# A change to a kernel

A Trainium2 kernel in raw Bass. Each change is traced through the code before it is run; then its result is given, and at the end why.

## The inputs

From the reference program:

~~~python
D_MODEL = 1024
BATCH = 1
SEQ = 512
DEPTH = 2
GRID_W = 64
CTX_LEN = 256
HEAD_DIM = 64
NA_HEADS = 6
NA_DIM = NA_HEADS * HEAD_DIM
NA_ROWS = 8
NA_COLS = 16
NA_QBLOCK = 16
NA_KSPAN = 32
HG_HEADS = 6
HG_DK = 64
HG_DV = 64
HG_DIM = HG_HEADS * HG_DV
HG_CHUNK = 64
CONV_DIM = 256
CONV_WIDTH = 3
MIX_DIM = NA_DIM + HG_DIM + CONV_DIM
N_EXPERTS = 16
EXPERT_DIM = 512
EC_CAPACITY_FACTOR = 2
ROPE_BASE = 10000.0
NORM_EPS = 1e-6
N_MOD = 6
N_A_LAYERS = DEPTH // 2
N_B_LAYERS = DEPTH - N_A_LAYERS
A_HEADS = D_MODEL // (2 * HEAD_DIM)
A_VDIM = 2 * HEAD_DIM
A_QK_WIDTH = A_HEADS * 2 * HEAD_DIM
A_V_WIDTH = A_HEADS * A_VDIM
B_HEADS = D_MODEL // HEAD_DIM
B_WIDTH = B_HEADS * HEAD_DIM
FFN_HIDDEN = 256 * ((8 * D_MODEL // 3 + 255) // 256)
BLOCK_Q = 128
NUM_BUCKETS = 32
MAX_DISTANCE = 128
N_MOD_2 = 9
EPS = 1e-6
_drawn_inputs = setup_inputs
def setup_inputs(seed=0):
    out = dict(first_inputs(seed))
    for name, value in second_inputs(seed + 1).items():
        if name != "x":
            out[name + "_2"] = value
    return out
def setup_inputs(seed=0):
    import zlib
    import numpy as np
    out = dict(_drawn_inputs(seed))
    spreads = {}
    factors = {'na_q_norm': 8.0,
     'na_k_norm': 8.0,
     'na_rpb': 6.395,
     'hg_norm': 3.269,
     'norm_g_2': 7.381,
     'a_lambda_2': 37.638,
     'a_subln_g_2': 25.517,
     'kv_ada_b_2': 7.976,
     'kv_norm_g_2': 8.0,
     'final_g_2': 8.079}
    for name, (base, spread) in spreads.items():
        noise = np.random.default_rng([zlib.crc32(name.encode()), seed]).standard_normal(out[name].shape)
        drawn = base * np.exp(spread * noise) if base else spread * noise
        out[name] = jnp.asarray(drawn.astype(out[name].dtype))
    for name, factor in factors.items():
        out[name] = (out[name] * factor).astype(out[name].dtype)
    return out
~~~

## The kernel

This version passes the check below. Parts that the changes do not touch are left out, as marked.

~~~python
from contextlib import ExitStack
import numpy as np
import concourse.bass as bass
from concourse import mybir
F32 = mybir.dt.float32
I32 = mybir.dt.int32
U32 = mybir.dt.uint32
F32R = mybir.dt.float32r
ALU = mybir.AluOpType
ACT = mybir.ActivationFunctionType
AX = mybir.AxisListType.X
P = 128
# ... lines 13 to 15 left out
NTOK = NLAT + NCTX
DEPTH = 2
NA_HEADS, DH = 6, 64
HEADS_PER_TILE = P // DH
NA_TILES = NA_HEADS // HEADS_PER_TILE
GRID_W, NA_ROWS, NA_COLS = 64, 8, 16
RPB_R, RPB_C = 2 * NA_ROWS - 1, 2 * NA_COLS - 1
RPB_HEAD = RPB_R * RPB_C
RPB_PAD = 48
RPB_ROW = RPB_HEAD + 2 * RPB_PAD
CHUNK = 128
N_EXP, EXP_DIM = 16, 512
CAP_LAT, CAP_CTX = 2 * NLAT // N_EXP, 2 * NCTX // N_EXP
N_MOD1, N_MOD2 = 6, 9
FFN = 2816
FT = FFN // P
FT_TILES = -(-FT // KT)
A_HEADS, B_HEADS = 8, 16
N_BUCKETS, MAX_DIST = 32, 128
# ... lines 35 to 41 left out
PT = {}
# ... lines 43 to 45 left out
T_Q, T_K, T_HQ, T_F, T_G = PT[Q0], PT[K0], PT[HQ0], PT[FF0], PT[G0]
N_PT = len(PT)
TT = NTOK // P
NA_DIM = NA_HEADS * DH
def param_columns():
    at, col = {}, 0
# ... lines 52 to 54 left out
        ("final_g", 8), ("subln", 1), ("fgate_b", 1), ("rel", 8), ("lam", 4), ("router", 256), ("fgate_w", 128),
    ]:
        at[name] = col
        col += n
    return at, col
PCOL, N_PARAM = param_columns()
# ... lines 61 to 67 stand in the diff
CCOL, N_CONST = const_columns()
def constants():
    c = np.zeros((P, N_CONST), np.float32)
    put = lambda name, a: c[: a.shape[0], CCOL[name]:CCOL[name] + a.shape[1]].__setitem__(slice(None), a)
    i = np.arange(P)
    put("ident", np.eye(P, dtype=np.float32))
# ... lines 74 to 76 left out
    for dst in range(P):
        b, o = dst // 16 % 4, dst % 16
        base = dst - dst % DH
        src, sign = {0: (16 + o, -1.0), 1: (o, 1.0), 2: (48 + o, -1.0), 3: (32 + o, 1.0)}[b]
        rot[base + src, dst] = sign
    put("rot", rot)
    put("iota", np.broadcast_to(np.arange(NLAT, dtype=np.float32), (P, NLAT)))
    put("ctx0", np.where(i < 32, 0, NLAT).astype(np.float32)[:, None])
    qc = i % GRID_W
    start = np.clip(qc - NA_COLS // 2, 0, GRID_W - NA_COLS)
    kc = np.arange(GRID_W)
    ok = (kc[None] >= start[:, None]) & (kc[None] < start[:, None] + NA_COLS)
# ... lines 89 to 100 stand in the diff
    t = np.arange(NLAT)
    inv = (np.float32(10000.0) ** (-np.arange(16, dtype=np.float32) / np.float32(16))).astype(np.float32)
    ar = (t // GRID_W).astype(np.float32)[:, None] * inv
    ac = (t % GRID_W).astype(np.float32)[:, None] * inv
    ang = np.concatenate([ar, ar, ac, ac], 1).astype(np.float32).T
    ang = np.concatenate([ang, ang], 0)
    return np.concatenate([np.cos(ang), np.sin(ang)], 1).astype(np.float32)
REL_W = 3 * P
def bucket_onehot():
    rel = 2 * P - 1 - np.arange(REL_W)
    n = np.maximum(rel, 0)
    half = N_BUCKETS // 2
# ... lines 113 to 142 left out
        self.sem = ctx.enter_context(nc.semaphore(name))
        self.count = 0
    def reserve(self, n):
        base = self.count
        self.count += n
        return base
def build(nc, wtile, wmod, conds, params, consts, rope, onehot, rpb, x_in, out, dbg=None, dbg_name="X", upto=99, limit=10 ** 9):
    with ExitStack() as ctx:
# ... lines 151 to 156 left out
        X = sb_split("X", KT * NTOK)
# ... lines 158 to 162 left out
        modc = sb("modc", 2 * 72 + 36)
        modn = sb("modn", 2 * 72)
        mods, cur = (modc, modn), [0]
        coef = sb("coef", 64)
        spare = sb("spare", 2048)
        lbc = sb("lbc", 24)
        tiny = sb("tiny", 32)
        small = sb_split("small", 2048)
# ... lines 171 to 173 left out
        psum = ctx.enter_context(nc.psum_tensor("psum", [P, 8 * 512], F32))
        bank = [psum[:, 512 * i:512 * i + 512] for i in range(8)]
        rpb_rows = nc.dram_tensor("rpb_rows", (DEPTH * NA_HEADS, GRID_W, RPB_ROW), F32, kind="Internal").ap()
# ... lines 177 to 182 left out
        sig = lambda name: Signal(ctx, nc, name)
# ... lines 184 to 189 left out
        act_step, dve_step = sig("act_step"), sig("dve_step")
        part_ready, part_used = sig("part_ready"), sig("part_used")
        sums_ready = sig("sums_ready")
        gate_ready = sig("gate_ready")
        scores_ready, scores_read, ctx_scaled = sig("scores_ready"), sig("scores_read"), sig("ctx_scaled")
        max_ready, exp_ready, probs_ready = sig("max_ready"), sig("exp_ready"), sig("probs_ready")
        probsT_ready, probsT_copied = sig("probsT_ready"), sig("probsT_copied")
        out_ready, out_copied = sig("out_ready"), sig("out_copied")
# ... lines 198 to 200 left out
        state_ready = sig("state_ready")
# ... lines 202 to 211 left out
        mod_used, cond_loaded, cond_ready, cond_saved = sig("mod_used"), sig("cond_loaded"), sig("cond_ready"), sig("cond_saved")
        params_in, x_in_loaded, rpb_spread = sig("params_in"), sig("x_in_loaded"), sig("rpb_spread")
        tile_normed, tile_high = sig("tile_normed"), sig("tile_high")
        square_ready, square_added, squares_summed = sig("square_ready"), sig("square_added"), sig("squares_summed")
        norm_ready, root_ready = sig("norm_ready"), sig("root_ready")
        kv_saved, kv_loaded = sig("kv_saved"), sig("kv_loaded")
# ... lines 218 to 225 stand in the diff
        Xv = X[:, :].rearrange("p (k t) -> p k t", k=KT)
        Hv = H[:, 0:KT * NTOK].rearrange("p (k t) -> p k t", k=KT)
        pt = lambda i, a=0, b=NTOK: PB[:, i * NTOK + a:i * NTOK + b]
        pr = lambda name, i=0, n=1: par[:, PCOL[name] + i:PCOL[name] + i + n]
        cn = lambda name, a, b: con[:, CCOL[name] + a:CCOL[name] + b]
        ident = cn("ident", 0, P)
        ones = cn("ones", 0, P)
# ... lines 233 to 248 left out
        def stage(flowing=False, **programs):
            start = {e: s.count for e, s in done.items()}
            for name, program in programs.items():
                def body(eng, name=name, program=program):
                    for other, s in done.items():
                        if not flowing and other != name and start[other] > seen[name].get(other, 0):
                            eng.wait_ge(s.sem, start[other])
                            seen[name][other] = start[other]
                    program(eng)
                    eng.drain().then_inc(done[name].sem, 1)
                {"tensor": block.tensor, "scalar": block.scalar, "vector": block.vector,
                 "gpsimd": block.gpsimd}[name](body)
                done[name].reserve(1)
        def chain(eng, s, ins):
            ins.then_inc(s.sem, 1)
            s.reserve(1)
            eng.wait_ge(s.sem, s.count)
        V = lambda eng, ins: chain(eng, dve_step, ins)
        A = lambda eng, ins: chain(eng, act_step, ins)
# ... lines 268 to 314 left out
            def apply(self, eng, step):
                n, nb = len(self.jobs), len(self.buffers)
                for i, (tile, which, col, width) in enumerate(self.jobs):
                    if i * self.steps // n == step:
                        if i == 0 and self.ready:
                            eng.wait_ge(cond_loaded.sem, self.ready)
                        eng.wait_ge(mod_in[i % nb].sem, self.base[i % nb] + 16 * (i // nb + 1))
                        crows = self.crows[0:2] if width == 2 else self.crows[-1:]
                        condition(eng, i, self.b_used, self.buffers[i % nb], lambda w: mod_col(which, w, col), crows, junk)
# ... lines 324 to 376 left out
        def token_parts(with_ctx):
            return [(0, NLAT, 0)] + ([(NLAT, NTOK, 1)] if with_ctx else [])
        part = lambda T, base, stride: (lambda k, a, b: T[:, base + k * stride + a:base + k * stride + b])
# ... lines 380 to 417 left out
            def poo(self, eng):
                for k, w in self.adds:
                    eng.wait_ge(square_ready.sem, self.b_ready + self.place[k, w] + 1)
                    if k > 1:
                        eng.wait_ge(square_added.sem, self.b_added + self.added[k - 1, w] + 1)
                    before = self.square(0, w) if k == 1 else self.total[w]
                    now, out = self.square(k, w), self.total[w]
                    if len(now.shape) == 3:
                        out = out.rearrange("p (x t) -> p x t", x=2)
                        before = before if k == 1 else out
                    nc.gpsimd.tensor_tensor(out, before, now, ALU.add).then_inc(square_added.sem, 1)
# ... lines 429 to 439 left out
        def norm_modulate(weight, shift, scale, with_ctx, squares, split=None, temp=None, saved=None, weights=None, flowing=True):
# ... lines 441 to 491 left out
            def poo(eng):
                if squares is not None:
                    squares.poo(eng)
# ... lines 495 to 539 left out
        def project(name, first, n, src, dest, with_ctx, scale=1.0, weights=None, normed=None, beside=None, form=None):
# ... lines 541 to 630 left out
        def residual(name, src, gate, with_ctx, parts_at, loaded_x=None):
# ... lines 632 to 745 left out
        def attention(units, S, ET, stats, sc_sets, finish_bank=7):
# ... lines 747 to 892 left out
        def load_tables(l):
            def sca(eng):
                eng.dma_start(H[:, 0:2 * NLAT], rope).then_inc(rope_loaded.sem, 16)
                eng.wait_ge(rpb_spread.sem, 16 * DEPTH * NA_HEADS)
                for h in range(NA_HEADS):
                    for up in range(2):
                        off = (l * NA_HEADS + h) * GRID_W * RPB_ROW + RPB_PAD + (1 - up) * RPB_C + NA_COLS - 1
                        src = bass.AP(tensor=rpb_rows.tensor, offset=off, ap=[[RPB_ROW - 1, 64], [RPB_C, 14], [1, GRID_W]])
                        eng.dma_start(BT[64 * up:64 * up + 64, h, :, :], src).then_inc(bias_loaded.sem, 16)
# ... lines 902 to 907 left out
        def neighbourhood():
            units = []
            for pair in range(NA_TILES):
                OTP = OT2[pair % 2]
                for j in range(NLAT // P):
                    halves = [slice(64 * o, 64 * o + 64) for o in range(2)]
                    q = lambda r, j=j, pair=pair: PB[r, (T_Q + pair) * NTOK + j * P:(T_Q + pair) * NTOK + (j + 1) * P]
                    kk = lambda r, a, b, pair=pair: PB[r, (T_K + pair) * NTOK + a:(T_K + pair) * NTOK + b]
                    bias = BT[:, 2 * pair:2 * pair + 2, 6 - 2 * j:14 - 2 * j, :].rearrange("p h r c -> p h (r c)")
                    dst = OTP[:, j * P:(j + 1) * P]
# ... lines 918 to 926 left out
        def context_attention():
            units = []
            for pair in range(NA_TILES):
                OTP = OT2[(NA_TILES + pair) % 2]
                for j in range(NCTX // P):
                    base = (T_Q + pair) * NTOK + NLAT + j * P
                    kbase = (T_K + pair) * NTOK + NLAT
                    units.append(dict(
# ... lines 935 to 939 left out
                        finish=([OTP[:, x * P:(x + 1) * P] for x in range(2)], Hv[:, pair, NLAT:NTOK]) if j == 1 else None))
            return units
        def recurrence(l, need_ctx, reload):
            KK = PB[:, 0:6 * NTOK]
            ZZ = PB[:, T_F * NTOK:(T_F + 6) * NTOK]
# ... lines 945 to 966 stand in the diff
            kT = [small[:, NTOK + b * P:NTOK + (b + 1) * P] for b in range(2)]
# ... lines 968 to 981 stand in the diff
            wanted = [need_ctx or ch < NLAT // P for _, _, ch, _, _ in units]
            leads = [v < NC - 1 for _, v, _, _, _ in units]
# ... lines 984 to 1021 stand in the diff
                        if x >= 1:
                            eng.wait_ge(probsT_copied.sem, b_kc + x)
                        nc.tensor.transpose(bank[4][:, 0:P], ks(c)[:, tok(u)], ident).then_inc(probsT_ready.sem, 1)
                    if wanted[u]:
                        for o in range(2):
                            r = slice(64 * o, 64 * o + 64)
                            mm = nc.tensor.matmul(within(u, o), kd(c)[r, tok(u)], qd(c)[r, tok(u)], start=True, stop=True)
                        mm.then_inc(scores_ready.sem, 1)
                def contribution(u):
                    if not leads[u]:
                        return
                    c, v, ch, d, i = units[u]
                    x = upto_l[u]
                    eng.wait_ge(probsT_copied.sem, b_kc + x + 1)
                    if x >= 1:
                        eng.wait_ge(state_ready.sem, b_st + x)
# ... lines 1038 to 1040 left out
                    mm.then_inc(sums_ready.sem, 1)
                def output(u):
                    if not wanted[u]:
                        return
                    c, v, ch, d, i = units[u]
                    x = upto_w[u]
                    if x >= 1:
                        eng.wait_ge(out_copied.sem, b_oc + x)
                    eng.wait_ge(probs_ready.sem, b_pr + x + 1)
                    if v:
                        eng.wait_ge(state_ready.sem, b_st + upto_l[u])
# ... lines 1052 to 1057 left out
                    mm.then_inc(out_ready.sem, 1)
                def head_sum(i, w):
                    x = len(heads) * i + w
                    a, b, _ = heads[w]
                    if w == 0:
                        eng.wait_ge(head_squared.sem, b_hs + i + 1)
                    if x:
                        eng.wait_ge(head_read.sem, b_hr + x)
                    nc.tensor.matmul(bank[7][:, 0:b - a], blk, pt(i, a, b), start=True, stop=True).then_inc(head_summed.sem, 1)
                scores(0)
# ... lines 1068 to 1077 stand in the diff
                    output(u)
# ... lines 1079 to 1084 stand in the diff
                        eng.wait_ge(probsT_ready.sem, b_kt + x + 1)
# ... lines 1086 to 1117 stand in the diff
                def head_log(i, w):
                    x = len(heads) * i + w
                    a, b, _ = heads[w]
                    eng.wait_ge(head_summed.sem, b_hm + x + 1)
                    nc.scalar.activation(pt(i, a, b), bank[7][:, 0:b - a], ACT.Ln, bias=cn("eps", 0, 1), scale=1.0 / DH).then_inc(head_read.sem, 1)
                    if w == len(heads) - 1:
# ... lines 1124 to 1167 stand in the diff
                    nc.vector.tensor_scalar(lf(c), lf(c), lbneg(c), lbcol(c), ALU.mult, ALU.add).then_inc(gate_bound.sem, 1)
                def running(c):
# ... lines 1170 to 1223 stand in the diff
                        return
                    c, v, ch, d, i = units[u]
                    eng.wait_ge(sums_ready.sem, b_su + upto_l[u] + 1)
                    if v == 0:
                        ins = nc.vector.tensor_copy(state[1], bank[6][:, 0:DH])
                    else:
                        eng.wait_ge(state_ready.sem, b_st + upto_l[u])
                        ins = nc.vector.scalar_tensor_tensor(state[(v + 1) % 2], state[v % 2], decay(d, i, ch), bank[6][:, 0:DH], ALU.mult, ALU.add)
                    ins.then_inc(state_ready.sem, 1)
                def head_apply(i):
                    eng.wait_ge(head_root.sem, b_ht + i + 1)
# ... lines 1235 to 1304 stand in the diff
            ROWS = CAP_LAT + CAP_CTX
            M = ROWS if with_ctx else CAP_LAT
            PAIRS, QUADS = N_EXP * CAP_LAT // P, N_EXP * CAP_CTX // P
            CTX0 = 32
            OUTL = PB[:, 0:PAIRS * D].rearrange("p (e n) -> p e n", e=PAIRS)
# ... lines 1310 to 1343 left out
            b_lg, b_sh, b_ex, b_af, b_at = (z.reserve(1) for z in (logits_ready, shift_ready, exp_ready, aff_ready, affT_ready))
# ... lines 1345 to 1466 left out
                def take(e, h):
                    eng.wait_ge(gath_ready.sem, b_ga + 2 * e + h + 1)
                    nc.scalar.copy(XG[0][:, 4 * h:4 * h + 4, 0:M], gathered(h)).then_inc(sums_ready.sem, 1)
                def put(e):
                    eng.wait_ge(tile_used, g0 + down_tile(e) + 4)
                    r = slice(CAP_LAT * (e % 2), CAP_LAT * (e % 2) + CAP_LAT)
                    rc = slice(CAP_CTX * (e % 4), CAP_CTX * (e % 4) + CAP_CTX)
                    for s in range(2):
                        ins = nc.scalar.activation(OUTL[r, e // 2, 512 * s:512 * s + 512], bank[6 + s][0:CAP_LAT, :], ACT.Copy, scale=gate_of[0:CAP_LAT, e:e + 1])
                        if with_ctx:
                            ins = nc.scalar.activation(OUTC[rc, e // 4, 512 * s:512 * s + 512], bank[6 + s][CAP_LAT:ROWS, :], ACT.Copy,
                                                       scale=gate_of[CAP_LAT:ROWS, e:e + 1])
                    ins.then_inc(down_copied.sem, 1)
# ... lines 1480 to 1538 left out
                def take(e, h):
                    eng.wait_ge(sums_ready.sem, b_gh + 2 * e + h + 1)
                    return nc.vector.tensor_tensor(XG[1][:, 4 * h:4 * h + 4, 0:M], gathered(h), XG[0][:, 4 * h:4 * h + 4, 0:M].bitcast(F32), ALU.subtract)
# ... lines 1542 to 1577 left out
            def poo(eng):
                for t in range(ntt):
                    eng.wait_ge(tok_copied.sem, b_tc + 2 * t + 2)
                    eng.dma_start(h_rows[l][t * P:(t + 1) * P, :], HT[:, t, :]).then_inc(tok_stored.sem, 16)
                eng.wait_ge(index_ready.sem, b_ix + 1)
                eng.wait_ge(tok_stored.sem, b_ts + 16 * ntt)
                for e in range(N_EXP):
                    if e >= 2:
                        eng.wait_ge(gath_ready.sem, b_ga + 2 * (e - 2) + 2)
                    eng.indirect_dma_start(out=XT[e % 2][0:M, :], out_offset=None, in_=h_rows[l][0:ntt * P, :],
                                           in_offset=bass.IndirectOffsetOnAxis(ap=row_of[:, e:e + 1], axis=0)).then_inc(rows_in[e % 2].sem, 16)
# ... lines 1589 to 1796 left out
                V(eng, nc.vector.tensor_tensor_scan(t2_, con[0:B_HEADS, CCOL["ones"]:CCOL["ones"] + 1].broadcast_to([B_HEADS, NLAT]), t1_, 0.0, ALU.mult, ALU.add))
# ... lines 1798 to 1945 left out
        stage(scalar=store)
# ... lines 1947 to 1949 left out
def feature_tiles(w, cols=None):
# ... lines 1951 to 1966 left out
    ins = [np.concatenate([row_tiles(g), row_tiles(u)]) for g, u in zip(gate, up)]
# ... lines 1968 to 1994 left out
    def put(name, block, i=0):
        par[:block.shape[0], PCOL[name] + i:PCOL[name] + i + block.shape[1]] = block
# ... lines 1997 to 2022 left out
~~~

## The check

Each version is built for the chip and then run in the instruction-level simulator with its race detector on. The run must end, and the outputs must be finite and agree with the reference within bounds. A version can fail by a data race, a semaphore race, a deadlock, NaN or inf, wrong values, a read of memory that it has not written, or a refusal by the build. The simulator fills memory that was never written with NaN and refuses most reads of bytes that still belong to an earlier tile. The race detector takes semaphore waits and drains, with what follows from them, as order. Queue order serves between TensorE's matmuls and transposes, except in the row-tile case below; on another engine it does not order a compute instruction's write after an earlier compute instruction's read, whatever the distance. It also counts as data races, when nothing orders them, two engines on one PSUM bank and 32-partition quadrant, reads included; two matmuls from different row tiles of one tiling mode into one bank and quadrant; and two Pool instructions in which different Q7 cores both read or both write the same 16 partitions, the cores being counted from each operand's start partition. A wait on an engine's compute instruction covers its earlier compute instructions. Most reads of SBUF or PSUM bytes last written under another tensor's name are refused, padding included.

## Change 1, to the kernel above

~~~diff
--- before.py
+++ after.py
@@ -61,7 +61,7 @@
 def const_columns():
     at, col = {}, 0
     for name, n in [("ident", P), ("ones", P), ("blk", P), ("rot", P), ("iota", NLAT), ("ctx0", 1), ("win", 64),
-                    ("causal", P), ("masks", 4 * P), ("eps", 1)]:
+                    ("causal", P), ("masks", 2 * P), ("eps", 1)]:
         at[name] = col
         col += n
     return at, col
@@ -89,12 +89,8 @@
     put("win", np.where(ok, 0.0, NEG).astype(np.float32))
     put("causal", np.where(i[:, None] >= i[None, :], 0.0, NEG).astype(np.float32))
     s, t = i[:, None], i[None, :]
-    levels = []
-    for half in (64, 32, 16):
-        levels.append((s // (2 * half) == t // (2 * half)) & (s // half % 2 == 0) & (t // half % 2 == 1))
-    pair = [levels[0] | levels[1] | levels[2], (s // 16 == t // 16) & (s <= t)]
-    both = pair + [m.T for m in pair]
-    put("masks", np.concatenate(both, 1).astype(np.float32))
+    diagonal = (s // 16 == t // 16) & (s <= t)
+    put("masks", np.concatenate([diagonal, diagonal.T], 1).astype(np.float32))
     put("eps", np.full((P, 1), EPS, np.float32))
     return c
 def rope_tables():
@@ -218,8 +214,8 @@
         expo_ready, decay_ready, cell_ready = sig("expo_ready"), sig("decay_ready"), sig("cell_ready")
         prod_ready, hid_split = sig("prod_ready"), sig("hid_split")
         gate_log, gate_low, gate_key, gate_sig = sig("gate_log"), sig("gate_low"), sig("gate_key"), sig("gate_sig")
-        gate_bound, gate_full, scan_ready, whole_ready = sig("gate_bound"), sig("gate_full"), sig("scan_ready"), sig("whole_ready")
-        expo_begun, expo_side, cell_side = sig("expo_begun"), sig("expo_side"), sig("cell_side")
+        gate_bound, gate_full, scan_ready = sig("gate_bound"), sig("gate_full"), sig("scan_ready")
+        between_copied, between_cleared = sig("between_copied"), sig("between_cleared")
         head_squared, head_summed, head_read, head_root = sig("head_squared"), sig("head_summed"), sig("head_read"), sig("head_root")
         n_stream = min(N_TILES, limit)
         block = ctx.enter_context(nc.Block())
@@ -945,22 +941,17 @@
             one = cn("ones", 0, 1)
             lbcol = lambda c: lbc[:, c:c + 1]
             lbneg = lambda c: lbc[:, 6 + c:7 + c]
-            NCELL = 6
+            NC = TT
+            cells = [(d, i) for d in range(2) for i in range(3)]
+            NCELL = len(cells)
             kk = lambda c: KK[:, c * NTOK:(c + 1) * NTOK]
             zz = lambda c: ZZ[:, c * NTOK:(c + 1) * NTOK]
             lf = lambda c: X[:, (c % 2) * NTOK:(c % 2 + 1) * NTOK]
-            b_gl, b_gw, b_gk, b_sc = (z.reserve(NCELL) for z in (gate_log, gate_low, gate_key, scan_ready))
-            b_wh = whole_ready.reserve(NCELL // 2) - NCELL // 2
-            b_gs, b_gb, b_gf = (z.reserve(NCELL) for z in (gate_sig, gate_bound, gate_full)) if l else (0, 0, 0)
-            b_eb, b_es, b_cs = (z.reserve(NCELL) for z in (expo_begun, expo_side, cell_side))
-            heads = token_parts(need_ctx)
-            b_hs, b_hm, b_hr, b_ht = head_squared.reserve(3), head_summed.reserve(3 * len(heads)), head_read.reserve(3 * len(heads)), head_root.reserve(3)
-            last_tok = heads[-1][1]
-            NC = TT
-            cells = [(d, i) for d in range(2) for i in range(3)]
+            carry = X[:, 2 * NTOK:3 * NTOK]
             WS = [[PB[:, 6 * NTOK:9 * NTOK]] + [PB[:, (9 + b) * NTOK:(10 + b) * NTOK] for b in range(3)],
                   [PB[:, N_PT * NTOK:(N_PT + 3) * NTOK]] + [H[:, KT * NTOK + b * NTOK:KT * NTOK + (b + 1) * NTOK] for b in range(2)] + [small[:, 0:NTOK]]]
             levels = lambda c: [WS[c % 2][0][:, n * NTOK:(n + 1) * NTOK] for n in range(3)]
+            padded = lambda c: spare[:, (c % 2) * NTOK:(c % 2 + 1) * NTOK]
             qd, kd = (lambda c: WS[c % 2][1]), (lambda c: WS[c % 2][2])
             qs = lambda c: WS[c % 2][3] if cells[c][0] else zz(c)
             ks = lambda c: zz(c) if cells[c][0] else WS[c % 2][3]
@@ -968,14 +959,9 @@
             state = [small[:, NTOK + 2 * P + b * DH:NTOK + 2 * P + (b + 1) * DH] for b in range(2)]
             sacc = [small[:, NTOK + 3 * P + b * 2 * P:NTOK + 3 * P + (b + 1) * 2 * P] for b in range(2)]
             decay = lambda d, i, c: modc[:, 144 + (3 * d + i) * TT + c:145 + (3 * d + i) * TT + c]
-            total = lambda d, i: coef[:, (3 * d + i) * TT:(3 * d + i + 1) * TT]
             halves = (64, 32, 16)
             by = lambda ap, n: ap.rearrange("p (c t) -> p c t", t=n)
-            def level_shift(engine, c, m):
-                d, half = cells[c][0], halves[m]
-                v = by(zz(c), 2 * half)
-                ref = v[:, :, half - 1 + d:half + d].broadcast_to([P, NTOK // (2 * half), 2 * half])
-                return engine.tensor_tensor(by(levels(c)[m], 2 * half), v, ref, ALU.subtract)
+            side = lambda ap, m, z: by(ap, 2 * halves[m])[:, :, z * halves[m]:(z + 1) * halves[m]]
             order = [[4, 5, 0, 1, 2, 3], [5, 4, 3, 2, 1, 0]]
             units = [(c, v, order[d][v], d, i) for c, (d, i) in enumerate(cells) for v in range(NC)]
             n = len(units)
@@ -984,38 +970,47 @@
             upto_w = [sum(wanted[:u]) for u in range(n + 1)]
             upto_l = [sum(leads[:u]) for u in range(n + 1)]
             tok = lambda u: slice(units[u][2] * P, (units[u][2] + 1) * P)
-            b_ex, b_de, b_ce = expo_ready.reserve(6), decay_ready.reserve(6), cell_ready.reserve(6)
             nw, nl = sum(wanted), sum(leads)
-            b_sr, b_pr, b_or, b_oc = (s.reserve(nw) for s in (scores_ready, probs_ready, out_ready, out_copied))
-            b_kt, b_kc, b_su, b_st = (s.reserve(nl) for s in (probsT_ready, probsT_copied, sums_ready, state_ready))
-            between = lambda u, o: bank[2 * (upto_w[u] % 2) + o][:, 0:P]
-            within = lambda u, o: bank[2 * (upto_w[u] % 2) + o][:, P:2 * P]
-            outb = lambda u: bank[5]
-            acc = lambda u: sacc[upto_w[u] % 2]
-            pair_of = lambda u, a: psum[:, 1024 * (upto_w[u] % 2):1024 * (upto_w[u] % 2) + 1024].rearrange("p (o t) -> p o t", o=2)[:, :, a:a + P]
-            keysT = lambda u: kT[upto_l[u] % 2]
+            b_gl, b_gw, b_gk, b_sc = (z.reserve(NCELL) for z in (gate_log, gate_low, gate_key, scan_ready))
+            b_gs = gate_sig.reserve(NCELL)
+            b_gb, b_gf = (z.reserve(NCELL) for z in (gate_bound, gate_full)) if l else (0, 0)
+            b_ex, b_de, b_ce = expo_ready.reserve(4 * NCELL), decay_ready.reserve(5 * NCELL), cell_ready.reserve(NCELL)
+            b_sr, b_bc, b_pr, b_or, b_oc = (z.reserve(nw) for z in (scores_ready, between_copied, probs_ready, out_ready, out_copied))
+            b_kt, b_kc, b_su, b_st = (z.reserve(nl) for z in (probsT_ready, probsT_copied, sums_ready, state_ready))
+            b_cl = between_cleared.reserve(2)
+            heads = token_parts(need_ctx)
+            b_hs, b_hm, b_hr, b_ht = head_squared.reserve(3), head_summed.reserve(3 * len(heads)), head_read.reserve(3 * len(heads)), head_root.reserve(3)
+            last_tok = heads[-1][1]
             HEAD_SQUARE = {(4, 2): 0, (5, 1): 1}
             HEAD_SUM = {(4, 4): (0, 0), (4, 5): (0, 1), (5, 2): (1, 0), (5, 3): (1, 1)}
             HEAD_APPLY = {(5, 0): 0, (5, 5): 1}
+            between = lambda u, o: bank[2 * (upto_w[u] % 2) + o][:, 0:P]
+            within = lambda u, o: bank[2 * (upto_w[u] % 2) + o][:, P:2 * P]
+            pair_of = lambda x, a: psum[:, 1024 * (x % 2):1024 * (x % 2) + 1024].rearrange("p (o t) -> p o t", o=2)[:, :, a:a + P]
+            outb = lambda u: bank[5]
+            acc = lambda u: sacc[upto_w[u] % 2]
+            keysT = lambda u: kT[upto_l[u] % 2]
             def ten(eng):
                 def scores(u):
                     c, v, ch, d, i = units[u]
                     if v == 0:
                         eng.wait_ge(cell_ready.sem, b_ce + c + 1)
-                        eng.wait_ge(cell_side.sem, b_cs + c + 1)
                     if wanted[u]:
                         x = upto_w[u]
                         if x >= 2:
                             eng.wait_ge(probs_ready.sem, b_pr + x - 1)
+                        if d and x - nw // 2 in (0, 1):
+                            eng.wait_ge(between_cleared.sem, b_cl + x - nw // 2 + 1)
                         t0 = ch * P
                         for m, half in enumerate(halves):
                             lv = levels(c)[m]
+                            keys = padded(c) if m == 2 else lv
                             for base in range(0, P, 2 * half):
                                 kb, qb = base + half * d, base + half * (1 - d)
-                                row, rows = (kb, half) if half >= 32 else (base, 2 * half)
+                                row, rows = (kb, half) if m < 2 else (base, 2 * half)
                                 for o in range(2):
                                     r = slice(64 * o, 64 * o + 64)
-                                    nc.tensor.matmul(between(u, o)[row:row + rows, qb:qb + half], lv[r, t0 + row:t0 + row + rows],
+                                    nc.tensor.matmul(between(u, o)[row:row + rows, qb:qb + half], keys[r, t0 + row:t0 + row + rows],
                                                      lv[r, t0 + qb:t0 + qb + half], start=True, stop=True)
                     if leads[u]:
                         x = upto_l[u]
@@ -1068,10 +1063,8 @@
                 contribution(0)
                 for u in range(n):
                     c, v = units[u][0:2]
-                    if (c, v) in HEAD_SUM:
-                        i, w = HEAD_SUM[c, v]
-                        if w < len(heads):
-                            head_sum(i, w)
+                    if (c, v) in HEAD_SUM and HEAD_SUM[c, v][1] < len(heads):
+                        head_sum(*HEAD_SUM[c, v])
                     if u + 1 < n:
                         scores(u + 1)
                         contribution(u + 1)
@@ -1079,6 +1072,40 @@
                 for w in range(len(heads)):
                     head_sum(2, w)
             def sca(eng):
+                def magnitude(c):
+                    A(eng, nc.scalar.activation(kk(c), zz(c), ACT.Abs))
+                    nc.scalar.activation(kk(c), kk(c), ACT.Exp, scale=-1.0).then_inc(act_step.sem, 1)
+                    act_step.reserve(1)
+                    return act_step.count
+                def logarithm(c, at):
+                    eng.wait_ge(act_step.sem, at)
+                    nc.scalar.activation(kk(c), kk(c), ACT.Ln, bias=one).then_inc(gate_log.sem, 1)
+                def complement(c):
+                    eng.wait_ge(gate_key.sem, b_gk + c + 1)
+                    if l:
+                        nc.scalar.activation(lf(c), lf(c), ACT.Exp)
+                    nc.scalar.activation(kk(c), kk(c), ACT.Exp, scale=-1.0).then_inc(gate_sig.sem, 1)
+                def bounded(c):
+                    eng.wait_ge(gate_bound.sem, b_gb + c + 1)
+                    nc.scalar.activation(lf(c), lf(c), ACT.Ln).then_inc(gate_full.sem, 1)
+                def level_decay(c, m):
+                    d = cells[c][0]
+                    lv = levels(c)[m]
+                    eng.wait_ge(expo_ready.sem, b_ex + 4 * c + m + 1)
+                    nc.scalar.activation(side(lv, m, 1 - d), side(lv, m, 1 - d), ACT.Exp)
+                    nc.scalar.activation(side(padded(c) if m == 2 else lv, m, d), side(lv, m, d), ACT.Exp, scale=-1.0).then_inc(decay_ready.sem, 1)
+                def near_decay(c):
+                    eng.wait_ge(expo_ready.sem, b_ex + 4 * c + 4)
+                    nc.scalar.activation(kd(c), qd(c), ACT.Exp, scale=-1.0)
+                    nc.scalar.activation(qd(c), qd(c), ACT.Exp).then_inc(decay_ready.sem, 1)
+                def far_decay(c):
+                    d = cells[c][0]
+                    nc.scalar.activation(modc[:, 144 + c * TT:144 + (c + 1) * TT], coef[:, c * TT:(c + 1) * TT], ACT.Exp)
+                    for t in range(TT):
+                        cols = slice(t * P, (t + 1) * P)
+                        ins = nc.scalar.activation(WS[c % 2][3][:, cols], zz(c)[:, cols], ACT.Exp, bias=coef[:, c * TT + t:c * TT + t + 1], scale=1.0 if d else -1.0)
+                    A(eng, ins)
+                    nc.scalar.activation(zz(c), zz(c), ACT.Exp, scale=-1.0 if d else 1.0).then_inc(decay_ready.sem, 1)
                 def keys(u):
                     if leads[u]:
                         x = upto_l[u]
@@ -1086,32 +1113,18 @@
                         if x >= 2:
                             eng.wait_ge(sums_ready.sem, b_su + x - 1)
                         nc.scalar.copy(keysT(u), bank[4][:, 0:P]).then_inc(probsT_copied.sem, 1)
-                def logarithms(c):
-                    A(eng, nc.scalar.activation(kk(c), zz(c), ACT.Abs))
-                    A(eng, nc.scalar.activation(kk(c), kk(c), ACT.Exp, scale=-1.0))
-                    nc.scalar.activation(kk(c), kk(c), ACT.Ln, bias=one).then_inc(gate_log.sem, 1)
-                def complements(c):
-                    eng.wait_ge(gate_key.sem, b_gk + c + 1)
-                    ins = nc.scalar.activation(kk(c), kk(c), ACT.Exp, scale=-1.0)
-                    if l:
-                        nc.scalar.activation(lf(c), lf(c), ACT.Exp).then_inc(gate_sig.sem, 1)
-                def bounded(c):
-                    eng.wait_ge(gate_bound.sem, b_gb + c + 1)
-                    nc.scalar.activation(lf(c), lf(c), ACT.Ln).then_inc(gate_full.sem, 1)
-                def decays(c, part):
-                    d = cells[c][0]
-                    if part == 0:
-                        eng.wait_ge(expo_ready.sem, b_ex + c + 1)
-                        eng.wait_ge(expo_side.sem, b_es + c + 1)
-                        lv = WS[c % 2][0]
-                        A(eng, nc.scalar.activation(lv, lv, ACT.Abs))
-                        nc.scalar.activation(lv, lv, ACT.Exp, scale=-1.0)
-                        nc.scalar.activation(modc[:, 144 + c * TT:144 + (c + 1) * TT], coef[:, c * TT:(c + 1) * TT], ACT.Exp)
-                    else:
-                        nc.scalar.activation(kd(c), qd(c), ACT.Exp, scale=-1.0)
-                        nc.scalar.activation(qd(c), qd(c), ACT.Exp)
-                        nc.scalar.activation(WS[c % 2][3], WS[c % 2][3], ACT.Exp)
-                        nc.scalar.activation(zz(c), zz(c), ACT.Exp, scale=-1.0 if d else 1.0).then_inc(decay_ready.sem, 1)
+                def copy_between(u):
+                    if wanted[u]:
+                        x = upto_w[u]
+                        if x >= 2:
+                            eng.wait_ge(out_ready.sem, b_or + x - 1)
+                        eng.wait_ge(scores_ready.sem, b_sr + x + 1)
+                        nc.scalar.copy(acc(u).rearrange("p (o t) -> p o t", o=2), pair_of(x, 0)).then_inc(between_copied.sem, 1)
+                def take(u):
+                    c, v, ch, d, i = units[u]
+                    if wanted[u] and d == 0:
+                        eng.wait_ge(out_ready.sem, b_or + upto_w[u] + 1)
+                        nc.scalar.copy(Hv[:, 3 + i, tok(u)], outb(u)[:, 0:P]).then_inc(out_copied.sem, 1)
                 def head_square(i):
                     eng.wait_ge(out_copied.sem, b_oc + upto_w[(4 + i) * NC])
                     nc.scalar.activation(pt(i, 0, last_tok), Hv[:, 3 + i, 0:last_tok], ACT.Square).then_inc(head_squared.sem, 1)
@@ -1124,44 +1137,63 @@
                         eng.wait_ge(head_read.sem, b_hr + x + 1)
                         nc.scalar.activation(pt(i, 0, last_tok), pt(i, 0, last_tok), ACT.Exp, scale=-0.5).then_inc(head_root.sem, 1)
                 nc.scalar.preload_act_table_set(LOG_EXP)
-                logarithms(0)
-                logarithms(1)
-                complements(0)
+                logarithm(0, magnitude(0))
+                complement(0)
                 if l:
                     bounded(0)
-                decays(0, 0)
-                decays(0, 1)
-                complements(1)
+                logarithm(1, magnitude(1))
+                for m in range(3):
+                    level_decay(0, m)
+                near_decay(0)
+                far_decay(0)
+                complement(1)
                 if l:
                     bounded(1)
                 keys(0)
+                copy_between(0)
                 for u in range(n):
                     c, v = units[u][0:2]
+                    near, far = c + 1 < NCELL, c + 2 < NCELL
+                    if u:
+                        take(u - 1)
                     if u + 1 < n:
                         keys(u + 1)
-                    if v == 0 and c + 2 < NCELL:
-                        logarithms(c + 2)
-                    if v in (1, 2) and c + 1 < NCELL:
-                        decays(c + 1, v - 1)
-                    if v == 2 and c + 2 < NCELL:
-                        complements(c + 2)
-                    if v == 3 and c + 2 < NCELL and l:
-                        bounded(c + 2)
-                    if (c, v) == (4, 2):
+                        copy_between(u + 1)
+                    if v == 0 and far:
+                        begun = magnitude(c + 2)
+                    if v == 1:
+                        if far:
+                            logarithm(c + 2, begun)
+                        if near:
+                            level_decay(c + 1, 0)
+                    if v == 2 and near:
+                        level_decay(c + 1, 1)
+                        level_decay(c + 1, 2)
+                    if v == 3 and near:
+                        near_decay(c + 1)
+                        if far and l:
+                            complement(c + 2)
+                    if v == 4:
+                        if near:
+                            far_decay(c + 1)
+                        if far and l:
+                            bounded(c + 2)
+                    if v == 5 and far and not l:
+                        complement(c + 2)
+                    if (c, v) == (4, 5):
                         reload(eng)
                     if (c, v) in HEAD_SQUARE:
                         head_square(HEAD_SQUARE[c, v])
-                    if (c, v) in HEAD_SUM:
-                        i, w = HEAD_SUM[c, v]
-                        if w < len(heads):
-                            head_log(i, w)
+                    if (c, v) in HEAD_SUM and HEAD_SUM[c, v][1] < len(heads):
+                        head_log(*HEAD_SUM[c, v])
                 head_square(2)
                 for w in range(len(heads)):
                     head_log(2, w)
             def vec(eng):
                 def low_log(c):
                     eng.wait_ge(gate_log.sem, b_gl + c + 1)
-                    nc.vector.scalar_tensor_tensor(lf(c), zz(c), 0.0, kk(c), ALU.min, ALU.subtract).then_inc(gate_low.sem, 1)
+                    V(eng, nc.vector.scalar_tensor_tensor(lf(c), zz(c), 0.0, kk(c), ALU.min, ALU.subtract))
+                    nc.vector.tensor_tensor(kk(c), zz(c), lf(c), ALU.subtract).then_inc(gate_key.sem, 1)
                 def bounds(c):
                     eng.wait_ge(gate_sig.sem, b_gs + c + 1)
                     nc.vector.tensor_scalar(kk(c), kk(c), lbneg(c), None, ALU.mult)
@@ -1170,54 +1202,51 @@
                     if l:
                         eng.wait_ge(gate_full.sem, b_gf + c + 1)
                     eng.wait_ge(gate_key.sem, b_gk + c + 1)
-                    for t in range(TT):
-                        ins = nc.vector.tensor_tensor_scan(zz(c)[:, t * P:(t + 1) * P], ones, lf(c)[:, t * P:(t + 1) * P], 0.0, ALU.mult, ALU.add)
-                    V(eng, ins)
-                    nc.vector.tensor_copy(coef[:, c * TT:(c + 1) * TT], zz(c)[:, P - 1:NTOK:P]).then_inc(scan_ready.sem, 1)
-                def exponents(c):
-                    d, i = cells[c]
-                    if d:
-                        eng.wait_ge(whole_ready.sem, b_wh + c + 1)
-                    for m in range(2):
-                        ins = level_shift(nc.vector, c, m)
-                        if m == 0:
-                            ins.then_inc(expo_begun.sem, 1)
+                    V(eng, nc.vector.tensor_tensor_scan(zz(c), carry, lf(c), 0.0, ALU.mult, ALU.add))
+                    ins = nc.vector.tensor_copy(coef[:, c * TT:(c + 1) * TT], zz(c)[:, P - 1:NTOK:P])
+                    if cells[c][0]:
+                        V(eng, ins)
+                        V(eng, nc.vector.tensor_tensor(zz(c), lf(c), zz(c), ALU.subtract))
+                def level_shift(c, m):
+                    d, half = cells[c][0], halves[m]
+                    v = by(zz(c), 2 * half)
+                    ref = v[:, :, half - 1 + d:half + d].broadcast_to([P, NTOK // (2 * half), 2 * half])
+                    nc.vector.tensor_tensor(by(levels(c)[m], 2 * half), v, ref, ALU.subtract).then_inc(expo_ready.sem, 1)
+                def near_shift(c):
                     v = by(zz(c), 16)
                     V(eng, nc.vector.tensor_tensor(by(qd(c), 16), v, v[:, :, 8:9].broadcast_to([P, NTOK // 16, 16]), ALU.subtract))
                     nc.vector.tensor_scalar(qd(c), qd(c), 85.0, -85.0, ALU.min, ALU.max).then_inc(expo_ready.sem, 1)
-                def apply(c, part):
+                def pad(c):
+                    nc.vector.memset(side(padded(c), 2, 1 - cells[c][0]), 0.0)
+                def level_product(c, m):
                     d, i = cells[c]
-                    q, k = pt(T_HQ + i), kk(c)
-                    if part == 0:
-                        eng.wait_ge(decay_ready.sem, b_de + c + 1)
-                        for m, half in enumerate(halves):
-                            for side, src in ((1 - d, q), (d, k)):
-                                w = lambda ap: by(ap, 2 * half)[:, :, side * half:(side + 1) * half]
-                                nc.vector.tensor_tensor(w(levels(c)[m]), w(levels(c)[m]), w(src), ALU.mult)
-                    else:
-                        nc.vector.tensor_tensor(qd(c), qd(c), q, ALU.mult)
-                        nc.vector.tensor_tensor(kd(c), kd(c), k, ALU.mult).then_inc(cell_ready.sem, 1)
+                    lv = levels(c)[m]
+                    k_side = side(padded(c) if m == 2 else lv, m, d)
+                    eng.wait_ge(decay_ready.sem, b_de + 5 * c + m + 1)
+                    nc.vector.tensor_tensor(side(lv, m, 1 - d), side(lv, m, 1 - d), side(pt(T_HQ + i), m, 1 - d), ALU.mult)
+                    nc.vector.tensor_tensor(k_side, k_side, side(kk(c), m, d), ALU.mult)
+                def near_product(c):
+                    eng.wait_ge(decay_ready.sem, b_de + 5 * c + 4)
+                    nc.vector.tensor_tensor(qd(c), qd(c), pt(T_HQ + cells[c][1]), ALU.mult)
+                    nc.vector.tensor_tensor(kd(c), kd(c), kk(c), ALU.mult)
+                def far_product(c):
+                    eng.wait_ge(decay_ready.sem, b_de + 5 * c + 5)
+                    nc.vector.tensor_tensor(qs(c), qs(c), pt(T_HQ + cells[c][1]), ALU.mult)
+                    nc.vector.tensor_tensor(ks(c), ks(c), kk(c), ALU.mult).then_inc(cell_ready.sem, 1)
                 def masked(u):
                     if not wanted[u]:
                         return
                     x, d = upto_w[u], units[u][3]
-                    if x >= 2:
-                        eng.wait_ge(out_ready.sem, b_or + x - 1)
-                    eng.wait_ge(scores_ready.sem, b_sr + x + 1)
-                    m = lambda z: cn("masks", (2 * d + z) * P, (2 * d + z + 1) * P)
-                    two = lambda ap: ap.unsqueeze(1).broadcast_to([P, 2, P])
-                    dst = acc(u).rearrange("p (o t) -> p o t", o=2)
-                    V(eng, nc.vector.tensor_tensor(dst, pair_of(u, 0), two(m(0)), ALU.mult))
-                    nc.vector.copy_predicated(dst, two(m(1).bitcast(I32)), pair_of(u, P)).then_inc(probs_ready.sem, 1)
+                    eng.wait_ge(between_copied.sem, b_bc + x + 1)
+                    mask = cn("masks", d * P, (d + 1) * P).bitcast(I32).unsqueeze(1).broadcast_to([P, 2, P])
+                    nc.vector.copy_predicated(acc(u).rearrange("p (o t) -> p o t", o=2), mask, pair_of(x, P)).then_inc(probs_ready.sem, 1)
+                    if d == 0 and x >= nw // 2 - 2:
+                        nc.vector.memset(pair_of(x, 0), 0.0).then_inc(between_cleared.sem, 1)
                 def take(u):
-                    if not wanted[u]:
-                        return
                     c, v, ch, d, i = units[u]
-                    eng.wait_ge(out_ready.sem, b_or + upto_w[u] + 1)
-                    dst = Hv[:, 3 + i, tok(u)]
-                    if d == 0:
-                        nc.vector.tensor_copy(dst, outb(u)[:, 0:P]).then_inc(out_copied.sem, 1)
-                    else:
+                    if wanted[u] and d:
+                        eng.wait_ge(out_ready.sem, b_or + upto_w[u] + 1)
+                        dst = Hv[:, 3 + i, tok(u)]
                         nc.vector.tensor_tensor(dst, dst, outb(u)[:, 0:P], ALU.add).then_inc(out_copied.sem, 1)
                 def advance(u):
                     if not leads[u]:
@@ -1235,70 +1264,67 @@
                     tile = Hv[:, 3 + i, 0:last_tok]
                     V(eng, nc.vector.scalar_tensor_tensor(tile, tile, pr("hgn", l), pt(i, 0, last_tok), ALU.mult, ALU.mult))
                     nc.vector.tensor_tensor(tile, tile, pt(T_G + i, 0, last_tok), ALU.mult)
-                for b in range(4):
-                    nc.vector.memset(bank[b][:, 0:P], 0.0)
+                for x in range(2):
+                    nc.vector.memset(pair_of(x, 0), 0.0)
+                pad(0)
+                pad(1)
+                V(eng, nc.vector.memset(carry, 1.0))
+                V(eng, nc.vector.memset(by(carry, P)[:, :, 0:1], 0.0))
                 low_log(0)
                 if l:
                     bounds(0)
                 running(0)
-                exponents(0)
+                for m in range(3):
+                    level_shift(0, m)
+                near_shift(0)
                 low_log(1)
-                apply(0, 0)
-                apply(0, 1)
+                for m in range(3):
+                    if m == 0:
+                        eng.wait_ge(gate_sig.sem, b_gs + 1)
+                    level_product(0, m)
+                near_product(0)
+                far_product(0)
                 if l:
                     bounds(1)
                 running(1)
                 for u in range(n):
                     c, v = units[u][0:2]
+                    near, far = c + 1 < NCELL, c + 2 < NCELL
                     masked(u)
                     if u:
                         take(u - 1)
                     advance(u)
-                    if v == 0 and c + 1 < NCELL:
-                        exponents(c + 1)
-                    if v == 1 and c + 2 < NCELL:
+                    if v == 0 and near:
+                        if cells[c + 1][0] and not cells[c - 1][0]:
+                            pad(c + 1)
+                        level_shift(c + 1, 0)
+                        level_shift(c + 1, 1)
+                    if v == 1 and near:
+                        level_shift(c + 1, 2)
+                        near_shift(c + 1)
+                    if v == 2 and far:
                         low_log(c + 2)
-                    if v in (3, 4) and c + 1 < NCELL:
-                        apply(c + 1, v - 3)
-                    if v == 3 and c + 2 < NCELL and l:
-                        bounds(c + 2)
-                    if v == 3 + l and c + 2 < NCELL:
-                        running(c + 2)
+                    if v == 3 and near:
+                        eng.wait_ge(gate_sig.sem, b_gs + c + 2)
+                        for m in range(3):
+                            level_product(c + 1, m)
+                    if v == 4:
+                        if far and l:
+                            bounds(c + 2)
+                        elif far:
+                            running(c + 2)
+                        if near:
+                            near_product(c + 1)
+                    if v == 5:
+                        if near:
+                            far_product(c + 1)
+                        if far and l:
+                            running(c + 2)
                     if (c, v) in HEAD_APPLY:
                         head_apply(HEAD_APPLY[c, v])
                 take(n - 1)
                 head_apply(2)
-            def poo(eng):
-                def key_sums(c):
-                    eng.wait_ge(gate_low.sem, b_gw + c + 1)
-                    nc.gpsimd.tensor_tensor(kk(c), zz(c), lf(c), ALU.subtract).then_inc(gate_key.sem, 1)
-                def whole(c):
-                    eng.wait_ge(scan_ready.sem, b_sc + c + 1)
-                    if cells[c][0]:
-                        nc.gpsimd.tensor_tensor(zz(c), lf(c), zz(c), ALU.subtract).then_inc(whole_ready.sem, 1)
-                def exponents(c):
-                    d, i = cells[c]
-                    eng.wait_ge(expo_begun.sem, b_eb + c + 1)
-                    level_shift(nc.gpsimd, c, 2)
-                    tot = total(d, i).unsqueeze(2).broadcast_to([P, TT, P])
-                    nc.gpsimd.tensor_tensor(by(WS[c % 2][3], P), tot, by(zz(c), P), ALU.add if d else ALU.subtract).then_inc(expo_side.sem, 1)
-                def apply(c):
-                    i = cells[c][1]
-                    eng.wait_ge(decay_ready.sem, b_de + c + 1)
-                    nc.gpsimd.tensor_tensor(ks(c), ks(c), kk(c), ALU.mult)
-                    nc.gpsimd.tensor_tensor(qs(c), qs(c), pt(T_HQ + i), ALU.mult).then_inc(cell_side.sem, 1)
-                key_sums(0)
-                exponents(0)
-                key_sums(1)
-                apply(0)
-                for c in range(NCELL - 1):
-                    exponents(c + 1)
-                    if c + 2 < NCELL:
-                        key_sums(c + 2)
-                    apply(c + 1)
-                    if c + 2 < NCELL:
-                        whole(c + 2)
-            stage(tensor=ten, scalar=sca, vector=vec, gpsimd=poo)
+            stage(tensor=ten, scalar=sca, vector=vec)
         def experts(l, with_ctx):
             parts = token_parts(with_ctx)
             ntt = TT if with_ctx else NLAT // P
~~~

### Trace

1. Hunks in order, without judgement.
- `const_columns`: "masks" goes from 4P to 2P columns.
- `constants`: the level masks go; a diagonal mask and its transpose remain.
- Signals: `whole_ready`, `expo_begun`, `expo_side` and `cell_side` go; `between_copied` and `between_cleared` arrive.
- Recurrence names: `carry` is X tile 2; `padded(c)` is one of two NTOK-column buffers in `spare`; reserves become 4 `expo_ready` and 5 `decay_ready` per cell, plus `gate_sig` in both layers.
- `ten`: drops the `cell_side` wait, waits on `between_cleared`, and reads level-2 keys from `padded(c)`.
- `sca`: split decays, `copy_between` (banks 0-3 to `acc`), and `take` for d=0.
- `vec`: subtraction, all products, one scan, PSUM clears, and only the predicated mask.
- `poo` is removed from the stage.

2. Space and indices. NTOK = 512+256 = 768. `padded` needs 2*768 = 1536 of the 2048 columns of `spare`. `carry` is X columns 1536..2303, inside KT*NTOK. `masks` index `d * P` to `(d + 1) * P` fits 2P. No allocation grows.

3. Does `between` now hold zeros wherever no level writes? For d=0, m=0 writes rows 0..63, cols 64..127. m=1 writes rows base..base+31, cols base+32..base+63. m=2 at base 0 writes rows 0..31, cols 16..31. Rows 16..31 there lie in a diagonal block and must be zero below the diagonal. Their keys are side 1 of `padded(c)`, which `pad(c)` clears through `side(padded(c), 2, 1 - cells[c][0])`. The rest is zero from the opening memsets. For d=1, m=2 writes rows 0..31, cols 0..15, with side 0 padded. The geometry is right.

4. Does the padding flip for d=1? At c=2, `cells[3][0] and not cells[1][0]` holds, so pad(3) runs. At c=3, cell 4 against cell 2 holds, so pad(4) runs. At c=4, cell 5 against cell 3 does not, and buffer 1 already has side 0 clear. Products and decays write only side d.

5. Could pad(c+1) or a level shift overwrite bytes TensorE still reads for c-1? With context unwanted, (c,0) is chunk 4 for d=0, so `masked(u)` returns at once. `advance(u)` still waits `sums_ready ... + upto_l[u] + 1`. That increment comes from contribution(c,0), issued after scores(c-1,5), and PE matmuls complete in order, as the Trainium skill's TensorE page says. Levels, padded and qd of c-1 are read by scores, so those writes are ordered. The lines of `output` that could read more are partly left out, but WS[..][3] is first rewritten at scalar (c,4). There d=0 has passed `take` for (c,3), and d=1 has passed `out_ready` of (c,3) through copy_between(c,5). Both follow all outputs of c-1.

6. The clear at the direction change. nw is 36 or 24, so nw//2 is 18 or 12. Clears occur at x=16,17 (or 10,11), two increments, matching `reserve(2)`. x=18 has the parity of 16 and waits for b_cl+1; x=19 waits for b_cl+2. The memset follows `between_copied`, so ScalarE's read of banks 0,1 is over. TensorE cannot re-enter those banks before the clear. No bank conflict and no stale half. `copy_predicated` reads cols P..2P, disjoint from the memset.

7. Bank sharing between ScalarE and VectorE. copy_between(x) waits `scores_ready` x+1; `masked` waits `between_copied` x+1; scores(x+2) waits `probs_ready` x+1. So one engine at a time uses each pair. `acc` is reused after `out_ready` x-1, which is the output two units before. Row tiles 0 and 64 still write different banks through `+ o`.

8. Counts per cell. expo_ready gets three level shifts plus `near_shift` = 4; the last wait is b_ex+4*5+4 = b_ex+24. decay_ready gets 3+1+1 = 5, last wait b_de+30. cell_ready gets one. gate_sig for c+1 is waited as b_gs+c+2, correct. gate_low and scan_ready are reserved without increments; no printed line waits on them.

9. Two engines increment `out_copied`: can a wait be met by either? Vector's first increment, x=nw//2, waits `out_ready` of that unit. TensorE issued that output only after `out_copied` reached b_oc+nw//2, all of ScalarE's increments. The sets are ordered, and Vector's read of `Hv` follows ScalarE's write by the same chain.

10. `act_step` between magnitude and logarithm: at v=0 `begun` is recorded; before v=1 only `take`, `keys` and `copy_between` run, none using `A`. far_decay at v=4 comes later. The counter stays monotonic.

11. The scan. `carry` is 1.0 with 0.0 at columns 0,128,...,640, each memset followed by `V`. State is 0*state+lf at each chunk start, the old restart. d=1 waits after copying totals, then forms lf-zz, matching the old gpsimd operation. Signs: for d=0 the query side has zz-ref <= 0 and keys use scale -1; for d=1, zz is minus the exclusive sum, so queries are again <= 0. Both agree with the old exp(-abs).

12. far_decay gives exp(total-zz) for d=0 and exp(total+zz) for d=1, as before. `A(eng, ins)` orders the six reads of zz before its in-place rewrite. coef was written before expo_ready +4. near_decay reads qd into kd and then rewrites qd with nothing between. Is that a write after an earlier read? By the stated rule it looks exposed, but the pair is unchanged from the version stated to pass, with the same operands; it is no new access.

13. kk and lf. low_log has `V` before rewriting kk. running waits gate_key. In l=1, complement waits gate_key, bounds waits gate_sig, bounded waits gate_bound and running waits gate_full, so products see the kk written in bounds. In l=0 products wait gate_sig.

14. Deadlock trial, l=1, middle cell: logarithm(c+2) scalar v1, low_log vector v2, complement scalar v3, bounds vector v4, bounded scalar v4, running vector v5. For c+1: shifts vector v0-v1, decays scalar v1-v4, products vector v3-v5, and scores(c+1,0) on TensorE in iteration (c,5). Within each engine no wait points at something queued behind its own consumer. In the prologue, low_log(1) needs logarithm(1), which precedes the level decays. At the end, head_apply(0) at (5,0) needs head_log at (4,4) and, in l=0, at (4,5), both reachable.

15. reload at (4,5): ScalarE has passed expo_ready of cell 5 at (4,3), which follows running(5), so carry and lf are finished. Whether X tile 2 is saved and reloaded, and who else holds `spare`, are in lines left out. The stage is not flowing, so earlier stages' engine reads are waited for. Removing poo leaves no wait on `whole_ready`, `expo_side` or `cell_side`, and `gate_key` is now raised by `low_log`.

16. The riskiest new access is the level-2 key read from `padded(c)` with its direction flip. The `pad(c + 1)` condition and `advance`'s `sums_ready` wait close it. No fault is found in the printed lines; the remaining doubt is the unseen ownership of X tile 2 and `spare`. The forecast is a pass.

Verdict before the run: it passes the check (chance of passing: 77 in 100).

### Result

The version failed with a data race.

~~~text
RaceCondition: Single-core race (core 0)
WRITE(small) without proper synchronization with prior op READ(small) which is PE instruction #1938, but this WRITE is only synchronized with PE instructions through #1935.
Prior Instruction I-3906 :  PE Matmult out=[dt.float32@psum_set+2560:[[4096, 64], [1, 128]]] in=[dt.float32@PB_set+12160:[[23552, 64], [1, 128]], dt.float32@small_set+1088:[[2048, 64], [1, 64]]] start_tensor_calc=False stop_tensor_calc=True tile_size=(64, 64) tile_position=(0, 0) 
Current Instruction I-5374 : DVE TensorScalarPtr wait:S[state_ready]>=2 out=[dt.float32@small_set+1088:[[2048, 128], [1, 64]]] in=[dt.float32@small_set+1024:[[2048, 128], [1, 64]], dt.float32@modc_set+144:[[180, 128], [1, 1]], dt.float32@psum_set+3072:[[4096, 128], [1, 64]]] op0=AluOpType.mult reverse0=False op1=AluOpType.add reverse1=False apply_transpose=False is_tensor_scalar_addr=False is_scalar_tensor_tensor=True is_tensor_tensor_scan=False negate_second_output=False  update:S[state_ready]++1
~~~

## Trying a fix

DVE I-5374 writes small 1088, `state[1]`, while PE matmul #1938 may still read it; DVE is synchronized only through PE #1935. The write, reading `state[0]` and `modc` 144, is `advance` at v=2 of cell 0; the matmul fits `output` at v=1. TensorE issues `contribution(u)` before `output(u - 1)`, so `sums_ready` does not cover that output. Formerly VectorE's `take(u - 1)` waited for its `out_ready` before `advance(u)`; the new `if wanted[u] and d:` drops that wait for d=0. The v=0 write of `state[1]` after the previous cell's v=5 output is exposed likewise. VectorE needs `out_ready` of every wanted u-1. Restoring only the wait inside `take` covers both places and leaves the d=0 copy on ScalarE.

~~~diff
--- before.py
+++ after.py
@@ -1245,6 +1245,7 @@
                 def take(u):
                     c, v, ch, d, i = units[u]
+                    if wanted[u]:
+                        eng.wait_ge(out_ready.sem, b_or + upto_w[u] + 1)
                     if wanted[u] and d:
-                        eng.wait_ge(out_ready.sem, b_or + upto_w[u] + 1)
                         dst = Hv[:, 3 + i, tok(u)]
                         nc.vector.tensor_tensor(dst, dst, outb(u)[:, 0:P], ALU.add).then_inc(out_copied.sem, 1)
~~~

Before `advance(u)` overwrites a state half, VectorE now waits for the output that last read it, in both directions. No count changes. A deadlock is unlikely: `output(u - 1)` needs ScalarE's `take(u - 2)` and `keys(u)`, both queued ahead of `copy_between(u)`, and `probs_ready` from the preceding `masked`. The remaining risk is a second race that the first hid, most likely around X tile 2 or `spare`, whose owners are in left-out lines. Chance of passing: 83 in 100.

The patched version passed the check.

The patched version passed, though it was not run on a chip. The run bears out that the `out_ready` wait, back in `take` for d=0, cures the overwrite; the v=0 write was not tested alone. The copy stays on ScalarE. VectorE gives up running ahead of the previous output in d=0, with some surplus: the wait at v=1 is for a v=0 output that does not wait for the state, and at v=5 `advance` writes nothing.

## Why change 1 failed

The deciding rule, from the Trainium skill's architecture page, is that engines are independent and unsynchronized access to the same memory is a real hazard. Before the change, the vector `take(u - 1)` ran ahead of `advance(u)` in both directions, and its `out_ready` wait protected the state. A chip could use the wrong state (not run).

The trace in hindsight. No step visited the reuse of `state`. Step 5 came nearest: it quoted the `sums_ready ... + upto_l[u] + 1` wait in `advance` and used it to protect the levels, but never asked whether it protects the buffer that `advance` itself writes. Step 9 followed the split of `take` over two engines only for the increments of `out_copied` and the order of the accesses to `Hv`. The wait that the vector `take` used to supply was not listed.

Step 16 therefore ranked the wrong access as riskiest, and its forecast of a pass was wrong. The matmul lines of `output` are left out; that they read `state` is taken from the operands in the message and from the printed `state_ready` wait.

To carry over. When a semaphore-waiting read moves from one engine to another, list every later access on the old engine that relied on that wait. For a two-slot state, check that its next write is ordered after the last reader, and not merely after a matmul issued before that reader.
